# A change to a kernel

A Trainium2 kernel in raw Bass. Each change is traced through the code before it is run; then its result is given, and at the end why.

## The inputs

From the reference program:

~~~python
D_MODEL = 1024
BATCH = 1
SEQ = 256
DEPTH = 2
N_META = 16
HEAD_DIM = 64
N_Q_HEADS = 8
N_KV_HEADS = 2
GROUP = N_Q_HEADS // N_KV_HEADS
ATTN_WIDTH = N_Q_HEADS * HEAD_DIM
KV_WIDTH = N_KV_HEADS * HEAD_DIM
WINDOW = 128
BLOCK = 128
CONV_CH = D_MODEL // 2
CONV_WIDTH = 31
N_BUCKETS = 32
MAX_DISTANCE = 128
D_FF = 2816
N_EXPERTS = 8
TOP_K = 2
D_EXPERT = 1408
N_DENSE = (DEPTH + 1) // 2
N_MOE = DEPTH // 2
ALPHA = (2 * DEPTH) ** 0.25
BETA = (8 * DEPTH) ** -0.25
LN_EPS = 1e-5
Q_END = ATTN_WIDTH
K_END = Q_END + KV_WIDTH
V_END = K_END + KV_WIDTH
GLU_END = V_END + 2 * CONV_CH
GA_END = GLU_END + D_MODEL
GC_END = GA_END + D_MODEL
IN_WIDTH = GC_END
GRID_W = 64
CTX_LEN = 256
N_MIXERS = 2
N_HEADS = 16
HEAD_DIM_2 = D_MODEL // N_HEADS
NA_KH = 8
NA_KW = 16
NA_QCB = NA_KW
NA_KCB = 2 * NA_KW
WA_KV_HEADS = 4
WA_GROUPS = N_HEADS // WA_KV_HEADS
WA_WINDOW = 128
WA_BLOCK = 128
FFN_RES = 0.5
ROPE_BASE = 10000.0
N_MOD = 9
ALPHA_2 = (2 * DEPTH) ** 0.25
NEG_INF = -1e30
def setup_inputs(seed=0):
    out = dict(first_inputs(seed))
    for name, value in second_inputs(seed + 1).items():
        if name != "x":
            out[name + "_2"] = value
    return out
def setup_inputs(seed=0):
    import zlib
    import numpy as np
    out = dict(_drawn_inputs(seed))
    spreads = {}
    factors = {'conv_b': 4.659,
     'conv_ln_g': 14.112,
     'conv_ln_b': 26.286,
     'sinks': 23.664,
     'ctx_2': 121.39,
     'b_mod_2': 7.934,
     'na_rpb_2': 64.0,
     'wa_sinks_2': 143.894,
     'rel_bias': 2.817,
     'c_ctx_2': 3.21}
    for name, (base, spread) in spreads.items():
        noise = np.random.default_rng([zlib.crc32(name.encode()), seed]).standard_normal(out[name].shape)
        drawn = base * np.exp(spread * noise) if base else spread * noise
        out[name] = __import__('jax').numpy.asarray(drawn.astype(out[name].dtype))
    for name, factor in factors.items():
        out[name] = (out[name] * factor).astype(out[name].dtype)
    return out
~~~

## The kernel

This version passes the check below. Parts that the changes do not touch are left out, as marked.

~~~python
import math
from contextlib import ExitStack, nullcontext
import numpy as np
import concourse.bass as bass
import concourse.mybir as mybir
F32 = mybir.dt.float32
F32R = mybir.dt.float32r
U32 = mybir.dt.uint32
ACT = mybir.ActivationFunctionType
ALU = mybir.AluOpType
AX_X = mybir.AxisListType.X
P = 128
D = 1024
KC = D // P
NMETA, SEQ, CTX = 16, 256, 256
L1 = NMETA + SEQ
T2 = SEQ + CTX
TALL = L1 + CTX
# ... lines 19 to 24 left out
KH = D_EXP // P
DOWN_CUT = 6
N_EXP = 8
# ... lines 28 to 33 stand in the diff
PIECES = 2
PIECE_SLOTS = 4
PIECE_W = 1024
# ... lines 37 to 41 left out
BW = 400
# ... lines 43 to 50 left out
V_CLN = V_B + 96
V_CB = V_CLN + 16
V_DW = V_CB + 8
V_BM = V_DW + 2 * KCV * TAPS
V_END = V_BM + 144
def shape_constants():
# ... lines 57 to 59 left out
    t = np.arange(SEQ)
# ... lines 61 to 89 left out
class Phase:
    def __init__(self, name, prev, n_iter, kinds, cols, last):
        self.name, self.n_iter, self.kinds, self.cols, self.n, self.last = name, n_iter, kinds, cols, len(kinds), last
# ... lines 93 to 107 left out
    def evacs(self, kind, i, s):
        if kind == "d":
            return self.d0 + self.kinds[:s].count("d") + i * self.kinds.count("d")
        return self.a0 + s - self.kinds[:s].count("d") + i * (self.n - self.kinds.count("d"))
# ... lines 112 to 132 left out
        before = self.prev if isinstance(i, int) and i == 0 else self
# ... lines 134 to 140 left out
        after = self.n - 1 - max(x for x in range(self.n) if x % BANK_SETS == s)
        assert set(self.kinds[self.n - BANK_SETS:]) == {kind}
        return kind, self.evacs(kind, i, 0) - after
def plan():
    ph = {}
    prev = None
    full, down = [W_STEP] * KH, [D_EXP] * KC
    def add(name, n_iter, kinds, cols=None):
        nonlocal prev
        prev = ph[name] = Phase(name, prev, n_iter, kinds, cols or [W_STEP] * len(kinds), name == "fb1")
# ... lines 151 to 154 left out
    for i in range(2):
        add(f"win{i}", 1, "aaa" + "dddd" + "a" * 8)
        add(f"proj{i}", 1, "dddd")
        add(f"wout{i}", 1, "dddd")
        if i == 0:
            add("ffn", 2, "d" * 19, full + down)
        else:
            add("moe", N_EXP, moe_kinds + "d" * 8, moe_cols + down)
    for i in range(2):
        add(f"fa{i}", 2, "d" * 19, full + down)
        if i == 0:
            add("naqkv", 3, "aaaa")
        else:
            add("waqkv", 1, "aaaaaa")
        add(f"wo{i}", 1, "dddd")
        add(f"fb{i}", 2, "d" * 19, full + down)
    return ph
class Tally:
    def __init__(self, sem):
        self.sem, self.n, self.off = sem, 0, 0
    def inc(self, ins, by=1):
        self.n += by
        ins.then_inc(self.sem, by)
        return ins
    @property
    def value(self):
        return self.n + self.off
def build(nc, ins, out, upto=99):
    ph = plan()
    ctx = ExitStack()
    with ctx:
        def sb(name, shape, dt=F32, where=None):
            return (where or ctx).enter_context(nc.sbuf_tensor(name, shape, dt))
        def sem(name):
            return ctx.enter_context(nc.semaphore(name))
# ... lines 190 to 192 left out
        H = sb("H", [P, KC, TALL])
        UH = sb("UH", [P, KC, TALL], F32R)
        UL = sb("UL", [P, KC, TALL], F32R)
        TMP = sb("TMP", [P, 4, T2])
        MLD = TMP[0:MOD_STEPS, 0:2, :].rearrange("p a (b n) -> p (a b) n", b=2)
        STD = sb("STD", [P, T2])
        RSTD = sb("RSTD", [P, T2])
# ... lines 200 to 205 left out
        ONES = sb("ONES", [P, P])
        ONESC = sb("ONESC", [P, P])
# ... lines 208 to 233 left out
        with ExitStack() as region:
# ... lines 235 to 237 left out
            SB2 = sb("SB2", [P, 4, T2], where=region)
            PT2 = sb("PT2", [P, 2, T2], where=region)
            OS2 = sb("OS2", [P, 4, P], where=region)
        with ExitStack() as region:
            SG = sb("SG", [P, 16, L1], where=region)
            HPAD = sb("HPAD", [P, KCV, TAPS - 1 + L1], where=region)
            CONV = sb("CONV", [P, KCV, L1], where=region)
            QS1 = sb("QS1", [P, 2, L1], where=region)
            VS1 = sb("VS1", [P, 3 * P], where=region)
            SB1 = sb("SB1", [P, 4, L1], where=region)
            PT1 = sb("PT1", [P, 2, 3 * P], where=region)
# ... lines 249 to 252 left out
            with ExitStack() as sub:
                Q1 = sb("Q1", [P, 6, L1], where=sub)
                B1 = [sb(f"B1_{q}", [P, 8, n], where=sub) for q, n in enumerate((NMETA, NMETA + P, L1))]
            with ExitStack() as sub:
                MIXH = sb("MIXH", [P, KC, L1], F32R, sub)
                MIXL = sb("MIXL", [P, KC, L1], F32R, sub)
        PS = [ctx.enter_context(nc.psum_tensor(f"PS{b}", [P, 512], F32)) for b in range(8)]
        bias_rows = nc.dram_tensor("bias_rows", (8, 2, P, BW), F32, kind="Internal").ap()
        rpb_rows = nc.dram_tensor("rpb_rows", (64, RPB_LEN), F32, kind="Internal").ap()
        mod_rows = nc.dram_tensor("mod_rows", (4, MOD_STEPS, 256), F32, kind="Internal").ap()
        na_bias = nc.dram_tensor("na_bias", (8, 2, 64, 2, 2, SEQ), F32, kind="Internal").ap()
        IDENT = CST[:, C_ID:C_ID + P]
        s_const = sem("s_const")
        s_x = sem("s_x")
        s_raw = [sem(f"s_raw{r}") for r in range(RAW_SLOTS)]
        s_hi = sem("s_hi")
        s_lo = sem("s_lo")
        s_pc = sem("s_pc")
        s_mr = [sem(f"s_mr{b}") for b in range(2)]
        s_mrl = sem("s_mrl")
        s_mrt = sem("s_mrt")
        s_mrs = sem("s_mrs")
        s_eva = sem("s_eva")
        s_evd = sem("s_evd")
        s_ms = sem("s_ms")
        s_uh = sem("s_uh")
        s_ul = sem("s_ul")
        s_um = sem("s_um")
# ... lines 281 to 291 left out
        s_dve = sem("s_dve")
# ... lines 293 to 308 left out
        s_rpb = sem("s_rpb")
        s_nas = sem("s_nas")
        s_brow = sem("s_brow")
# ... lines 312 to 317 stand in the diff
        s_rt = sem("s_rt")
        s_gate = sem("s_gate")
        s_gexp = sem("s_gexp")
# ... lines 321 to 329 left out
        U_IDX = {n: k for k, n in enumerate(U_BEFORE)}
        S_BEFORE = ["ffn", "moe", "fa0", "naqkv", "fb0", "fa1", "waqkv", "fb1"]
        S_IDX = {n: k for k, n in enumerate(S_BEFORE)}
        LNS = ["emb", "cv0", "a0", "b0", "cv1", "a1", "b1", "2a0", "2n0", "2b0", "2a1", "2n1", "2b1"]
        LN_IDX = {n: k for k, n in enumerate(LNS)}
        LN_BASE, base = {}, 0
        for n in LNS:
            LN_BASE[n] = base
            base += KCV if n.startswith("cv") else KC
        UM_IDX = {n: k for k, n in enumerate(["fa0", "naqkv", "fb0", "fa1", "waqkv", "fb1"])}
        SIL_BASE, base = {}, 0
        for n in ("win0", "ffn", "win1", "moe", "fa0", "fb0", "fa1", "fb1"):
            SIL_BASE[n] = base
            base += KCV if n.startswith("win") else KH * ph[n].n_iter
        HID_BASE, base = {}, 0
        for n in ("ffn", "moe", "fa0", "fb0", "fa1", "fb1"):
            HID_BASE[n] = base
            base += KH * ph[n].n_iter
        def iterate(eng, p, body):
            if p.last:
                for i in range(p.n_iter):
# ... lines 351 to 362 left out
        for name, nq, groups, inner, values in (
                ("b0", 3, 1, 4, 1), ("b1", 2, 1, 4, 1), ("na", 4, 1, 8, 8), ("wa", 2, 2, 4, 2)):
# ... lines 365 to 420 left out
        def reach(eng, sm, value):
            if not (isinstance(value, int) and value <= 0):
                eng.wait_ge(sm, value)
        def vec(col, n=1):
            return VEC[:, col:col + n]
# ... lines 426 to 430 left out
        def _(sp):
            def load(p, i, s, src):
                if not (p.prev is None and s < RAW_SLOTS):
                    sp.wait_ge(s_lo, p.raw_user(i, s))
                sp.dma_start(RAW[:, s % RAW_SLOTS, 0:p.cols[s]], src).then_inc(s_raw[s % RAW_SLOTS], 16)
# ... lines 436 to 453 left out
            def bias_tiles(layer):
# ... lines 455 to 462 left out
                for q, (q0, nq) in enumerate(((0, NMETA), (NMETA, P), (NMETA + P, P))):
                    nk = q0 + nq
                    pieces = [(0, 0, NMETA)] + ([(1, NMETA, nk - NMETA)] if q else [])
                    for v, k0, n in pieces:
                        src = bass.AP(tensor=bias_rows.tensor, offset=v * P * BW + L1 - q0 + k0,
                                      ap=[[BW - 1, nq], [2 * P * BW, 8], [1, n]])
                        sp.dma_start(B1[q][0:nq, :, k0:k0 + n], src).then_inc(s_b1, 16)
# ... lines 470 to 485 left out
            for i in range(DEPTH):
                experts(f"fa{i}", 2 + N_EXP + 4 * i)
                if i == 0:
                    p = ph["naqkv"]
                    with sp.Fori(0, p.n_iter) as it:
                        for s in range(4):
                            load(p, it, s, ins["w_na"][it * 4 + s])
                else:
                    straight("waqkv", ins["w_wa"])
                straight(f"wo{i}", ins["w_o"][i])
                if i == 0:
# ... lines 497 to 499 left out
                    with sp.Fori(0, a.inner) as it:
# ... lines 501 to 504 left out
                experts(f"fb{i}", 2 + N_EXP + 4 * i + 2)
            sp.wait_ge(s_ln, LN_BASE["2b1"] + KC)
            sp.dma_start(out, H[:, :, NMETA:L1]).then_inc(s_out, 16)
            sp.wait_ge(s_out, 16)
        @block.gpsimd
        def _(pool):
            pool.memset(ONES[:, :], 1.0 / D).then_inc(s_ms, 1)
            pool.memset(ONESC[:, :], 1.0 / CONVC).then_inc(s_ms, 1)
            pool.memset(EPST[:, :], EPS).then_inc(s_ms, 1)
            pool.dma_start(rpb_rows, ins["na_rpb"].to_broadcast([64, RPB_LEN])).then_inc(s_rpb, 16)
            pool.wait_ge(s_rpb, 16)
            for qr in range(4):
                for h in range(16):
                    src = bass.AP(tensor=rpb_rows.tensor,
                                  offset=h * RPB_R * RPB_C + (7 - qr) * RPB_C + 15,
                                  ap=[[RPB_LEN - 1, 64], [RPB_C, 4], [1, 64]])
                    dst = na_bias[h // 2, qr % 2, :, qr // 2, h % 2, :].rearrange("q (r k) -> q r k", r=4)
                    pool.dma_start(dst, src).then_inc(s_nas, 16)
            def stage_queries(a, it, half, src, c0, n):
                reach(pool, s_sc, a.unit0 + it * a.units - (0 if half else a.units // 2))
# ... lines 525 to 530 stand in the diff
                    pool.wait_ge(s_stq, 2 * atts["b1"].it0)
                pool.memset(HPAD[:, :, 0:TAPS - 1], 0.0).then_inc(s_ms, 1)
                a = atts[f"b{i}"]
# ... lines 534 to 539 stand in the diff
                            stage_queries(a, it, half, Q1, 0, L1)
            def modulate(name, ln, layer, idx, n):
                for c in range(KC):
# ... lines 543 to 545 left out
                    for st, (t0, nt) in enumerate(STREAM):
                        if t0 < NMETA + n:
                            last = pool.tensor_scalar(TMP[:, c % 4, t0 - NMETA:t0 - NMETA + nt], H[:, c, t0:t0 + nt],
                                                      mod(layer, idx + 1, c, st), mod(layer, idx, c, st), ALU.mult, ALU.add)
# ... lines 550 to 552 left out
            modulate("fa0", "b1", 0, 0, T2)
            modulate("naqkv", "2a0", 0, 3, T2)
            a = atts["na"]
            pool.wait_ge(s_um, KC * UM_IDX["fb0"])
            pool.wait_ge(s_evd, ph["naqkv"].d0)
            pool.wait_ge(s_stq, 2 * a.it0)
            pool.memset(QS2[:, :, :], 0.0).then_inc(s_zero, 1)
            pool.wait_ge(s_eva, ph["naqkv"].evacs("a", 3, 0))
            pool.wait_ge(s_zero, 3)
            with pool.Fori(0, a.inner) as it:
                for half in range(2):
# ... lines 564 to 566 left out
                    for qt in range(2):
                        nbv = NB[:, qt, half, :].rearrange("p (r k) -> p r k", r=4)
                        last = pool.tensor_tensor(nbv, nbv, mask, ALU.add)
# ... lines 570 to 578 left out
            pool.wait_ge(s_evd, ph["waqkv"].d0)
# ... lines 580 to 587 left out
            pool.wait_ge(s_stq, 2 * (a.it0 + a.groups * a.inner))
            modulate("fb1", "2n1", 1, 6, SEQ)
        @block.tensor
        def _(pe):
# ... lines 592 to 607 left out
            def begin(p, i, s):
                if s >= BANK_SETS or p.n_iter > 1:
                    kind, count = p.bank_user(i, s)
                    pe.wait_ge(s_evd if kind == "d" else s_eva, count)
            def all_evacuated(p):
                if p.a0:
                    pe.wait_ge(s_eva, p.a0)
                if p.d0:
                    pe.wait_ge(s_evd, p.d0)
# ... lines 617 to 636 left out
            def chunks(t, c0, n):
                return lambda k: t[:, k, c0:c0 + n]
            def experts(name, c0, n):
                p = ph[name]
                all_evacuated(p)
                def body(i):
                    s = 0
                    for k in range(KH):
                        pair_step(p, i, s, chunks(UH, c0, n), chunks(UL, c0, n), U_IDX[name] if k == 0 else None)
# ... lines 646 to 649 left out
                    for m in range(KC):
                        begin(p, i, s)
                        for h, ks in enumerate((range(DOWN_CUT), range(DOWN_CUT, KH))):
# ... lines 653 to 657 left out
            def straight(name, c0, n, u=True, ranges=None, xh=UH, xl=UL):
                p = ph[name]
                all_evacuated(p)
# ... lines 661 to 671 stand in the diff
                    pe.wait_ge(s_sq, b0 + c + 1)
                    last = pe.matmul(PS[1][:, 0:n], ones[:, :], TMP[:, c % 4, 0:n], start=(c == 0), stop=(c == cs - 1))
                    last.then_inc(s_sqf, 1)
            def attention(name):
                a = atts[name]
                def values():
                    for v, src in enumerate(a.vsrc):
                        if v >= 2:
                            pe.wait_ge(s_vs, a.kv0 + v - 1)
                        for j, (c, nt) in enumerate(a.vt):
                            last = pe.transpose(PS[3 + v % 2][0:nt, j * P:(j + 1) * P], src[:, c:c + nt], IDENT)
                        last.then_inc(s_vt, 1)
                def scores(it, u, grp):
# ... lines 685 to 689 left out
                    pe.matmul(PS[u % 3][0:nq, 0:nk], a.qs[:, half, q0:q0 + nq], a.keysof(it, grp, k0, nk),
                              start=True, stop=True).then_inc(s_sc, 1)
                def turn(it, u):
                    half, qt, k0, nk, tiles = unit_of(a, u)
                    nq = a.qts[qt][1]
                    pe.wait_ge(s_ex, a.unit0 + it * a.units + u + 1)
                    reach(pe, s_pt, freed(a, it, u, 2))
                    for x, j in enumerate(tiles):
                        c, nt = a.vt[j]
                        last = pe.transpose(PS[3 + u % 2][0:nt, x * P:x * P + nq],
                                            a.sbf[0:nq, u % 4, c - k0:c - k0 + nt], IDENT[0:nq, 0:nq])
                    last.then_inc(s_tp, 1)
                def times_values(it, u, grp):
# ... lines 703 to 706 left out
                    for x, j in enumerate(tiles):
                        nt = a.vt[j][1]
                        last = pe.matmul(PS[5 + u % 2][0:nq, 0:HD], a.pt[0:nt, u % 2, x * P:x * P + nq],
                                         a.valuesof(it, grp, nt, j * P + HD * half),
                                         start=(x == 0), stop=(x == len(tiles) - 1))
                    last.then_inc(s_pv, 1)
                def pair(i, grp, more):
                    it = i + grp * a.inner
                    for u in range(a.units):
                        turn(it, u)
                        later = later_unit(a, it, u + 3, more)
                        if later:
                            scores(*later, grp)
                        times_values(it, u, grp)
                    pe.wait_ge(s_o, a.unit0 + it * a.units + a.units)
                    reach(pe, s_atl, a.it0 + it)
                    for q, (q0, nq) in enumerate(a.qts):
                        last = pe.transpose(PS[7][:, q0:q0 + nq], a.os[0:nq, q, :], IDENT[0:nq, 0:nq])
                    last.then_inc(s_ot, 1)
                values()
                pe.wait_ge(s_vs, a.kv0 + a.values)
                for grp in range(a.groups):
                    for u in range(3):
                        scores(grp * a.inner, u, grp)
                    for loop in pairs_of_heads(pe, a, a.inner - 1):
                        with loop as i:
                            pair(i, grp, True)
                    pair(a.inner - 1, grp, False)
            pe.wait_ge(s_ms, 3)
            pe.wait_ge(s_const, 16 * 10)
# ... lines 737 to 749 stand in the diff
                pe.wait_ge(s_ul, KC * (U_IDX["win0" if i == 0 else "win1"] + 1))
                pe.wait_ge(s_mixl, (KCV + KC) * i + KCV)
                for s in range(p.n):
                    if s >= 2:
                        pe.wait_ge(s_evd, p.evacs("d", 0, s - 1))
                    for b in range(2):
                        groups = [(PS[4 * (s % 2) + 2 * m + b][:, 0:n],
                                   [(k * 256 + m * P, UH[:, 4 * b + k, c0:c0 + n], UL[:, 4 * b + k, c0:c0 + n])
                                    for k in range(KCV)], True, True) for m in range(2)]
                        piece_product(p, 0, s, b, groups)
# ... lines 760 to 766 stand in the diff
                        for k in range(KC):
                            last = pe.matmul(PS[2][:, 8 * t:8 * t + 8], H[:, k, NMETA + t * P:NMETA + (t + 1) * P],
                                             RT[:, k, :], start=(k == 0), stop=(k == KC - 1))
                    last.then_inc(s_rt, 1)
                    pe.wait_ge(s_gate, 2)
                    for t in range(2):
                        for e in range(N_EXP):
                            last = pe.matmul(PS[4 + e // 2][:, (e % 2) * SEQ + t * P:(e % 2) * SEQ + (t + 1) * P],
# ... lines 775 to 779 left out
                nm = "moe" if i else "ffn"
                if i == 1:
                    pe.wait_ge(s_mrl, 16)
                    pe.wait_ge(s_evd, ph["fa0"].d0)
                    for j in range(2):
                        for r in range(4):
# ... lines 786 to 796 stand in the diff
                    with pe.Fori(0, p.n_iter) as it:
                        for s in range(4):
                            pair_step(p, it, s, chunks(UH, NMETA, T2), chunks(UL, NMETA, T2), U_IDX["naqkv"] if s == 0 else None)
                    pe.wait_ge(s_eva, p.evacs("a", 3, 0))
                    attention("na")
                else:
                    p = ph["waqkv"]
                    straight("waqkv", 0, 0, True, [(NMETA, SEQ)] * 4 + [(NMETA, T2)] * 2)
                    pe.wait_ge(s_eva, p.evacs("a", 0, 6))
                    for c in range(10):
                        if c >= 2:
                            pe.wait_ge(s_rope, c - 1)
                        pe.matmul(PS[c % 2][:, 0:SEQ], CST[:, C_PERM:C_PERM + P], QKV[:, c, 0:SEQ],
                                  start=True, stop=True).then_inc(s_rsw, 1)
                    pe.wait_ge(s_rope, 10)
# ... lines 812 to 820 stand in the diff
                             (RB[0:NBUCK, :], ins["rel_bias"]), (RB[NBUCK:NBUCK + 1, :], ins["neg_row"]),
                             (RT[:, :, :], ins["router"]), (CC[:, :, :], ins["cond"])):
                act.dma_start(dst, src).then_inc(s_const, 16)
            for l in range(2):
                act.dma_start(SK1[:, l, :], ins["sinks"][l:l + 1, :].to_broadcast([P, 8])).then_inc(s_const, 16)
            act.dma_start(SK2[:, :], ins["sinks_2"].to_broadcast([P, 16])).then_inc(s_const, 16)
            act.dma_start(H[:, :, 0:L1], ins["tokens"]).then_inc(s_x, 16)
            act.dma_start(H[:, :, L1:TALL], ins["ctx"]).then_inc(s_x, 16)
# ... lines 829 to 840 left out
            def norm(name, src, dst, gcol, c0, n, func=ACT.Identity, u=None):
                b0, cs = LN_BASE[name], (KCV if name.startswith("cv") else KC)
                for c in range(cs):
                    act.wait_ge(s_xc, b0 + c + 1)
                    if b0 + c >= 4:
                        act.wait_ge(s_sqf, b0 + c - 3)
                    act.activation(TMP[:, c % 4, 0:n], src[:, c, c0:c0 + n], ACT.Square).then_inc(s_sq, 1)
                act.wait_ge(s_sqf, b0 + cs)
                act.activation(STD[:, 0:n], PS[1][:, 0:n], ACT.Sqrt, bias=EPST[:, 0:1]).then_inc(s_std, 1)
                lag, make = u or (0, None)
                for c in range(cs + lag):
                    if c < cs:
                        act.wait_ge(s_nrm, b0 + c + 1)
                        act.activation(dst[:, c, c0:c0 + n], src[:, c, c0:c0 + n], func,
                                       bias=vec(gcol + cs + c), scale=vec(gcol + c)).then_inc(s_ln, 1)
                    if c >= lag and make:
                        make(c - lag)
            def plain_u(name, c0, n, ln):
                def make(c):
                    act.wait_ge(s_ln, LN_BASE[ln] + c + 1)
                    act.activation(UH[:, c, c0:c0 + n], H[:, c, c0:c0 + n], ACT.Copy).then_inc(s_uh, 1)
# ... lines 862 to 867 left out
            def scale_h(name, c0, n):
# ... lines 869 to 871 left out
                act.mul(H[:, :, c0:c0 + n], H[:, :, c0:c0 + n], ALPHA).then_inc(s_hs, 1)
            def experts(name, n):
                p = ph[name]
                def body(i):
                    s = 0
                    for k in range(KH):
# ... lines 878 to 884 left out
                        act.wait_ge(s_evd, p.evacs("d", i, s + 1))
# ... lines 886 to 889 left out
                        if p.kinds[s] == "a":
# ... lines 891 to 896 left out
                            act.wait_ge(s_eva, p.evacs("a", i, s + 1))
# ... lines 898 to 913 left out
            def attention(name):
                a = atts[name]
                def exps(it, u):
# ... lines 917 to 923 left out
                    if a.sink:
                        c = 2 * it + half
                        col = SK1[:, a.layer, bass.ds(c, 1)] if name[0] == "b" else SK2[:, bass.ds(c, 1)]
                        last = act.activation(ESK[0:nq, b:b + 1], col[0:nq, :], ACT.Exp, bias=NM[0:nq, b:b + 1])
                    last.then_inc(s_ex, 1)
                def copy_turned(it, u):
                    half, qt, k0, nk, tiles = unit_of(a, u)
                    nq = a.qts[qt][1]
                    reach(act, s_pv, freed(a, it, u, 2))
                    act.wait_ge(s_tp, a.unit0 + it * a.units + u + 1)
                    if nq == P and all(a.vt[j][1] == P for j in tiles):
                        act.activation(a.pt[:, u % 2, 0:len(tiles) * P], PS[3 + u % 2][:, 0:len(tiles) * P],
                                       ACT.Copy).then_inc(s_pt, 1)
                    else:
                        for x, j in enumerate(tiles):
                            nt = a.vt[j][1]
                            last = act.activation(a.pt[0:nt, u % 2, x * P:x * P + nq],
                                                  PS[3 + u % 2][0:nt, x * P:x * P + nq], ACT.Copy)
                        last.then_inc(s_pt, 1)
                def values():
                    for v, dst in enumerate(a.vdst):
# ... lines 945 to 947 left out
                        else:
                            for j, (c, nt) in enumerate(a.vt):
                                last = act.activation(dst[0:nt, j * P:(j + 1) * P], PS[3 + v % 2][0:nt, j * P:(j + 1) * P],
                                                      ACT.Copy)
                        last.then_inc(s_vs, 1)
                def pair(i, grp, more):
                    it = i + grp * a.inner
                    for u in range(a.units):
                        copy_turned(it, u)
                        later = later_unit(a, it, u + 2, more)
                        if later:
                            exps(*later)
                    act.wait_ge(s_ot, a.it0 + it + 1)
                    act.activation(UH[:, bass.ds(it, 1), a.u0 + a.lo:a.u0 + a.hi].rearrange("p a t -> p (a t)"),
                                   PS[7][:, a.lo:a.hi], ACT.Copy).then_inc(s_ath, 1)
                values()
                for grp in range(a.groups):
                    for u in range(2):
                        exps(grp * a.inner, u)
                    for loop in pairs_of_heads(act, a, a.inner - 1):
                        with loop as i:
                            pair(i, grp, True)
                    pair(a.inner - 1, grp, False)
            act.wait_ge(s_const, 16 * 10)
            act.activation(SCF[:, :, :], CC[:, :, :], ACT.Silu).then_inc(s_silc, 1)
# ... lines 973 to 978 left out
            norm("emb", H, H, V_EMB, 0, L1, u=plain_u("win0", 0, L1, "emb"))
            for i in range(DEPTH):
                c0, n = (0, L1) if i == 0 else (NMETA, SEQ)
                p = ph[f"win{i}"]
                for s in range(3):
                    copy_step(p, 0, s, (Q1[:, 2 * s, :], Q1[:, 2 * s + 1, :]), L1, SCALE if s < 2 else 1.0)
                for s in range(3, 7):
                    ahead(p, 0, s, (0,))
                    multiplied(act, p, 0, s)
                    if s >= 5:
                        act.wait_ge(s_evd, p.evacs("d", 0, s - 1))
                    act.activation(TMP[:, s % 2, 0:L1], PS[2 * (s % BANK_SETS) + 1][:, 0:L1], ACT.Sigmoid).then_inc(s_sil, 1)
                    ahead(p, 0, s, (1,))
                for s in range(7, 15):
                    ahead(p, 0, s, (0,))
                    multiplied(act, p, 0, s)
                    for j in range(2):
                        last = act.activation(SG[:, 2 * (s - 7) + j, :], PS[2 * (s % BANK_SETS) + j][:, 0:L1], ACT.Sigmoid)
# ... lines 997 to 999 left out
                norm(f"cv{i}", CONV, CONV, V_CLN + 8 * i, c0, n, ACT.Silu)
                for c in range(KCV):
                    act.wait_ge(s_ln, LN_BASE[f"cv{i}"] + c + 1)
                    act.activation(UH[:, 4 + c, c0:c0 + n], CONV[:, c, c0:c0 + n], ACT.Copy).then_inc(s_mixh, 1)
# ... lines 1004 to 1012 left out
                nm = "moe" if i else "ffn"
# ... lines 1014 to 1031 left out
            for i in range(DEPTH):
                nb = T2 if i == 0 else SEQ
                scale_h(f"fa{i}", NMETA, T2)
                experts(f"fa{i}", T2)
                nm = "waqkv" if i else "naqkv"
# ... lines 1037 to 1062 left out
        def _(dve):
            own = Tally(s_dve)
            def link(ins):
                own.inc(ins)
                dve.wait_ge(s_dve, own.value)
# ... lines 1068 to 1088 left out
            def norm(name, src, c0, n, u=None):
                b0, cs = LN_BASE[name], (KCV if name.startswith("cv") else KC)
                dve.wait_ge(s_mean, LN_IDX[name] + 1)
                for c in range(cs):
                    x = src[:, c, c0:c0 + n]
                    dve.tensor_tensor(x, x, PS[0][:, 0:n], ALU.subtract).then_inc(s_xc, 1)
                dve.wait_ge(s_std, LN_IDX[name] + 1)
                dve.wait_ge(s_sq, b0 + cs)
                link(dve.reciprocal(RSTD[:, 0:n], STD[:, 0:n]))
                lag, make = u or (0, None)
                for c in range(cs + lag):
                    if c < cs:
                        x = src[:, c, c0:c0 + n]
                        dve.tensor_tensor(x, x, RSTD[:, 0:n], ALU.mult).then_inc(s_nrm, 1)
                    if c >= lag and make:
                        make(c - lag)
# ... lines 1105 to 1112 left out
            def experts(name, c0, n, gate=None):
# ... lines 1114 to 1116 left out
                def body(i):
                    s = 0
                    for k in range(KH):
# ... lines 1120 to 1122 left out
                        dve.tensor_tensor(HT[:, k % 2, 0:n], SIL[:, k % 2, 0:n], PS[2 * (s % BANK_SETS) + 1][:, 0:n],
                                          ALU.mult).then_inc(s_evd, 1)
# ... lines 1125 to 1127 left out
                        dve.wait_ge(s_evd, p.evacs("d", i, s + 1))
# ... lines 1129 to 1136 left out
                    for m in range(KC):
# ... lines 1138 to 1143 left out
                        if m == 0:
                            dve.wait_ge(s_evd, p.evacs("d", i, s))
                        if moe:
# ... lines 1147 to 1149 left out
                            dve.tensor_tensor(x, x, HT[:, m % 2, 0:n], ALU.add).then_inc(s_evd, 1)
                        elif gate is None:
                            x = H[:, m, c0:c0 + n]
                            dve.tensor_tensor(x, x, ps[:, 0:n], ALU.add).then_inc(s_evd, 1)
# ... lines 1154 to 1166 left out
            def gated(ps, m, n, gate):
# ... lines 1168 to 1172 left out
                last.then_inc(s_evd, 1)
            def attention(name):
# ... lines 1175 to 1204 left out
                def scaled(it, u):
# ... lines 1206 to 1208 left out
                    if a.sink:
                        link(dve.tensor_tensor(DEN[0:nq, b:b + 1], DEN[0:nq, b:b + 1], ESK[0:nq, b:b + 1], ALU.add))
                    link(dve.reciprocal(RDEN[0:nq, b:b + 1], DEN[0:nq, b:b + 1]))
                    dve.wait_ge(s_pv, a.unit0 + it * a.units + u + 1)
                    dve.tensor_scalar(a.os[0:nq, qt, HD * half:HD * half + HD], PS[5 + u % 2][0:nq, 0:HD],
                                      RDEN[0:nq, b:b + 1], None, ALU.mult).then_inc(s_o, 1)
                def pair(i, grp, more):
                    it = i + grp * a.inner
                    reach(dve, s_ot, a.it0 + it)
                    for u in range(a.units):
                        later = later_unit(a, it, u + 3, more)
# ... lines 1220 to 1230 left out
                for grp in range(a.groups):
                    for u in range(3):
                        biased(grp * a.inner, u)
                    for loop in pairs_of_heads(dve, a, a.inner - 1):
                        with loop as i, looped(i, a.inner - 1, per):
                            pair(i, grp, True)
# ... lines 1237 to 1253 stand in the diff
            link(dve.tensor_scalar(NSK2[:, :], SK2[:, :], -1.0, None, ALU.mult))
            for s in range(AHEAD):
                for h in range(PIECES):
                    low(ph["win0"], 0, s, h)
            norm("emb", H, 0, L1, low_u("win0", 0, L1))
            for i in range(DEPTH):
                c0, n = (0, L1) if i == 0 else (NMETA, SEQ)
                p = ph[f"win{i}"]
                for s in range(3):
                    ahead(p, 0, s)
                dve.wait_ge(s_ms, 4 + i)
                for s in range(3, 7):
                    ahead(p, 0, s, (0,))
                    multiplied(dve, p, 0, s)
                    dve.wait_ge(s_sil, SIL_BASE[f"win{i}"] + s - 2)
                    dve.tensor_tensor(HPAD[:, s - 3, TAPS - 1:TAPS - 1 + L1], PS[2 * (s % BANK_SETS)][:, 0:L1],
                                      TMP[:, s % 2, 0:L1], ALU.mult).then_inc(s_evd, 1)
                    ahead(p, 0, s, (1,))
                dve.wait_ge(s_evd, p.evacs("d", 0, 7))
                for s in range(7, 15):
                    ahead(p, 0, s)
                    conv(i, c0, n, 4 * (s - 7), min(4 * (s - 6), TAPS))
                dve.wait_ge(s_b1, 16 * 5 * (i + 1))
                attention(f"b{i}")
                norm(f"cv{i}", CONV, c0, n)
                for c in range(KCV):
                    dve.wait_ge(s_mixh, (KCV + KC) * i + c + 1)
                    dve.tensor_tensor(UL[:, 4 + c, c0:c0 + n], CONV[:, c, c0:c0 + n],
                                      UH[:, 4 + c, c0:c0 + n].bitcast(F32), ALU.subtract).then_inc(s_mixl, 1)
                p = ph[f"proj{i}"]
                for s in range(4):
                    ahead(p, 0, s, (0,))
                    multiplied(dve, p, 0, s)
                    for m in range(2):
# ... lines 1288 to 1291 left out
                        if m:
                            second.then_inc(s_evd, 1)
                            dve.wait_ge(s_evd, p.evacs("d", 0, s + 1))
                        else:
                            link(second)
                        dve.tensor_tensor(TMP[:, 2 + m, 0:n], TMP[:, 0, 0:n], TMP[:, 1, 0:n], ALU.add).then_inc(s_mix, 1)
                        dve.wait_ge(s_mixh, (KCV + KC) * i + KCV + c + 1)
# ... lines 1299 to 1302 left out
                for s in range(4):
# ... lines 1304 to 1308 left out
                    last.then_inc(s_evd, 1)
                    ahead(p, 0, s, (1,))
                nm = "moe" if i else "ffn"
# ... lines 1312 to 1340 left out
                dve.wait_ge(s_evd, ph[nm].evacs("d", ph[nm].n_iter, 0))
                if i == 1:
# ... lines 1343 to 1348 left out
                    dve.wait_ge(s_dve, own.value)
# ... lines 1350 to 1354 left out
                    dve.wait_ge(s_dve, own.value)
# ... lines 1356 to 1362 left out
            for i in range(DEPTH):
                nb = T2 if i == 0 else SEQ
                experts(f"fa{i}", NMETA, T2, (i, 2))
                dve.wait_ge(s_evd, ph[f"fa{i}"].evacs("d", 2, 0))
                nm = "waqkv" if i else "naqkv"
# ... lines 1368 to 1374 left out
                else:
                    for s in range(6):
                        ahead(p, 0, s)
                    dve.wait_ge(s_eva, p.evacs("a", 0, 6))
                    for c in range(10):
# ... lines 1380 to 1383 left out
                        dve.tensor_tensor(x, x, TMP[:, c % 2, 0:SEQ], ALU.add).then_inc(s_rope, 1)
                    attention("wa")
                p = ph[f"wo{i}"]
                dve.wait_ge(s_hs, S_IDX[nm] + 1)
                for s in range(4):
# ... lines 1389 to 1397 left out
                    last.then_inc(s_evd, 1)
# ... lines 1399 to 1401 left out
                dve.wait_ge(s_evd, ph[f"fb{i}"].evacs("d", 2, 0))
# ... lines 1403 to 1475 left out
def kernel(**inputs):
# ... lines 1477 to 1480 left out
    ins = {k: nc.dram_tensor(f"in_{k}", a.shape, F32, kind="ExternalInput").ap() for k, a in arrays.items()}
# ... lines 1482 to 1486 left out
~~~

## The check

Each version is built for the chip and then run in the instruction-level simulator with its race detector on. The run must end, and the outputs must be finite and agree with the reference within bounds. A version can fail by a data race, a semaphore race, a deadlock, NaN or inf, wrong values, a read of memory that it has not written, or a refusal by the build. The simulator fills memory that was never written with NaN and refuses most reads of bytes that still belong to an earlier tile.

## Change 1, to the kernel above

~~~diff
--- before.py
+++ after.py
@@ -28,6 +28,7 @@
 CONVC = 512
 KCV = CONVC // P
 TAPS = 31
+DVE_CONV = 3
 NBUCK = 32
 NEG = -1e30
 RAW_SLOTS = 4
@@ -312,6 +313,7 @@
         s_browd = sem("s_browd")
         s_b1 = sem("s_b1")
         s_cv = sem("s_cv")
+        s_pcv = sem("s_pcv")
         s_mix = sem("s_mix")
         s_mixh = sem("s_mixh")
         s_mixl = sem("s_mixl")
@@ -525,6 +527,21 @@
                 r = slice(HD * half, HD * half + HD)
                 pool.tensor_copy(a.qs[r, half, 0:n], src[r, bass.ds(it, 1), c0:c0 + n]
                                  .rearrange("p a t -> p (a t)")).then_inc(s_stq, 1)
+            def conv(layer, c0, n):
+                pool.wait_ge(s_evd, ph[f"win{layer}"].evacs("d", 0, 7))
+                chunks = range(DVE_CONV, KCV)
+                taps0 = layer * TAPS * len(chunks)
+                for w in range(TAPS):
+                    for x, c in enumerate(chunks):
+                        src = HPAD[:, c, c0 + w:c0 + w + n]
+                        y = CONV[:, c, c0:c0 + n]
+                        tap = vec(V_DW + (layer * KCV + c) * TAPS + w)
+                        if w == 0:
+                            last = pool.tensor_scalar(y, src, tap, vec(V_CB + 4 * layer + c), ALU.mult, ALU.add)
+                        else:
+                            pool.wait_ge(s_pcv, taps0 + (w - 1) * len(chunks) + x + 1)
+                            last = pool.scalar_tensor_tensor(y, src, tap, y, ALU.mult, ALU.add)
+                        last.then_inc(s_pcv, 1)
             for i in range(DEPTH):
                 if i == 1:
                     pool.wait_ge(s_pc, ph["win1"].p0)
@@ -534,6 +551,10 @@
                 pool.memset(QS1[:, :, :], 0.0).then_inc(s_zero, 1)
                 pool.wait_ge(s_eva, ph[f"win{i}"].evacs("a", 0, 3))
                 pool.wait_ge(s_zero, i + 1)
+                c0, n = (0, L1) if i == 0 else (NMETA, SEQ)
+                pool.wait_ge(s_ms, 4 + i)
+                conv(i, c0, n)
+                pool.wait_ge(s_pcv, (i + 1) * TAPS * (KCV - DVE_CONV))
                 for loop in pairs_of_heads(pool, a, a.inner):
                     with loop as it:
                         for half in range(2):
@@ -661,11 +682,10 @@
                 for s in range(p.n):
                     cc, nn = ranges[s] if ranges else (c0, n)
                     pair_step(p, 0, s, chunks(xh, cc, nn), chunks(xl, cc, nn), U_IDX[name] if u and s == 0 else None)
-            def norm(name, src, ones, c0, n, waits):
+            def norm(name, src, ones, c0, n, sm, there):
                 b0, cs = LN_BASE[name], (KCV if name.startswith("cv") else KC)
-                for sm, v in waits:
-                    pe.wait_ge(sm, v)
                 for c in range(cs):
+                    pe.wait_ge(sm, there(c))
                     last = pe.matmul(PS[0][:, 0:n], ones[:, :], src[:, c, c0:c0 + n], start=(c == 0), stop=(c == cs - 1))
                 last.then_inc(s_mean, 1)
                 for c in range(cs):
@@ -737,13 +757,14 @@
             pe.matmul(PS[0][0:8, 0:BW], RB[:, :], OHT[:, 0:BW], start=True, stop=True).then_inc(s_brow, 1)
             pe.matmul(PS[1][0:8, 0:BW], RB[:, :], OHT[:, BW:2 * BW], start=True, stop=True).then_inc(s_brow, 1)
             pe.wait_ge(s_brow, 4)
-            norm("emb", H, ONES, 0, L1, [(s_x, 32)])
+            norm("emb", H, ONES, 0, L1, s_x, lambda c: 32)
             for i in range(DEPTH):
                 c0, n = (0, L1) if i == 0 else (NMETA, SEQ)
                 straight(f"win{i}", 0, L1)
                 pe.wait_ge(s_eva, ph[f"win{i}"].evacs("a", 0, 15))
                 attention(f"b{i}")
-                norm(f"cv{i}", CONV, ONESC, c0, n, [(s_cv, KCV * (i + 1))])
+                pe.wait_ge(s_pcv, (i + 1) * TAPS * (KCV - DVE_CONV))
+                norm(f"cv{i}", CONV, ONESC, c0, n, s_cv, lambda c: DVE_CONV * (i + 1))
                 p = ph[f"proj{i}"]
                 all_evacuated(p)
                 pe.wait_ge(s_atl, atts[f"b{i}"].it0 + 4)
@@ -760,7 +781,7 @@
                 p = ph[f"wout{i}"]
                 pe.wait_ge(s_mixl, (KCV + KC) * (i + 1))
                 straight(f"wout{i}", c0, n, False, None, MIXH, MIXL)
-                norm(f"a{i}", H, ONES, c0, n, [(s_evd, ph[f"wout{i}"].evacs("d", 0, 4))])
+                norm(f"a{i}", H, ONES, c0, n, s_evd, lambda c: ph[f"wout{i}"].evacs("d", 0, c // 2 + 1))
                 if i == 1:
                     pe.wait_ge(s_ln, LN_BASE["a1"] + KC)
                     for t in range(2):
@@ -786,11 +807,11 @@
                             last = pe.transpose(PS[3 + j][:, r * MOD_STEPS:(r + 1) * MOD_STEPS],
                                                 MLD[:, r, j * P:(j + 1) * P], IDENT[0:MOD_STEPS, 0:MOD_STEPS])
                     last.then_inc(s_mrt, 1)
-                norm(f"b{i}", H, ONES, c0, n, [(s_evd, ph[nm].evacs("d", ph[nm].n_iter, 0))])
+                norm(f"b{i}", H, ONES, c0, n, s_evd, lambda c: ph[nm].evacs("d", ph[nm].n_iter, 0) - KC + c + 1)
             for i in range(DEPTH):
                 nb = T2 if i == 0 else SEQ
                 experts(f"fa{i}", NMETA, T2)
-                norm(f"2a{i}", H, ONES, NMETA, T2, [(s_evd, ph[f"fa{i}"].evacs("d", 2, 0))])
+                norm(f"2a{i}", H, ONES, NMETA, T2, s_evd, lambda c: ph[f"fa{i}"].evacs("d", 2, 0) - KC + c + 1)
                 if i == 0:
                     p = ph["naqkv"]
                     all_evacuated(p)
@@ -812,9 +833,9 @@
                     attention("wa")
                 pe.wait_ge(s_atl, atts["na" if i == 0 else "wa"].it0 + 8)
                 straight(f"wo{i}", NMETA, nb, False)
-                norm(f"2n{i}", H, ONES, NMETA, nb, [(s_evd, ph[f"wo{i}"].evacs("d", 0, 4))])
+                norm(f"2n{i}", H, ONES, NMETA, nb, s_evd, lambda c: ph[f"wo{i}"].evacs("d", 0, c // 2 + 1))
                 experts(f"fb{i}", NMETA, nb)
-                norm(f"2b{i}", H, ONES, NMETA, nb, [(s_evd, ph[f"fb{i}"].evacs("d", 2, 0))])
+                norm(f"2b{i}", H, ONES, NMETA, nb, s_evd, lambda c: ph[f"fb{i}"].evacs("d", 2, 0) - KC + c + 1)
         @block.scalar
         def _(act):
             for dst, src in ((CST[:, :], ins["consts"]), (VEC[:, :], ins["vectors"]), (OHT[:, :], ins["onehot"]),
@@ -1237,17 +1258,17 @@
                     pair(a.inner - 1, grp, False)
             def conv(layer, c0, n, lo, hi):
                 for w in range(lo, hi):
-                    for c in range(KCV):
+                    for c in range(DVE_CONV):
                         x = HPAD[:, c, c0 + w:c0 + w + n]
                         y = CONV[:, c, c0:c0 + n]
                         tap = vec(V_DW + (layer * KCV + c) * TAPS + w)
                         if w == 0:
                             own.inc(dve.tensor_scalar(y, x, tap, vec(V_CB + 4 * layer + c), ALU.mult, ALU.add))
                         elif w < TAPS - 1:
-                            dve.wait_ge(s_dve, own.value - KCV + 1)
+                            dve.wait_ge(s_dve, own.value - DVE_CONV + 1)
                             own.inc(dve.scalar_tensor_tensor(y, x, tap, y, ALU.mult, ALU.add))
                         else:
-                            dve.wait_ge(s_dve, own.value - KCV + 1 + c)
+                            dve.wait_ge(s_dve, own.value - DVE_CONV + 1 + c)
                             dve.scalar_tensor_tensor(y, x, tap, y, ALU.mult, ALU.add).then_inc(s_cv, 1)
             dve.wait_ge(s_const, 16 * 10)
             own.inc(dve.tensor_scalar(NSK1[:, :, :], SK1[:, :, :], -1.0, None, ALU.mult))
~~~

### Trace

1. Hunks in order.
   - `DVE_CONV = 3`: new constant, with KCV = 4.
   - `s_pcv`: new semaphore.
   - Pool `conv`: reads HPAD and VEC, writes CONV chunk 3, increments `s_pcv`.
   - Pool main loop: waits `s_ms`, runs `conv`, waits `s_pcv`, then stages queries.
   - PE `norm`: one wait per chunk instead of a wait list; writes PS[0].
   - Call sites: emb, cv, a, b, 2a, 2n and 2b pass a semaphore and a per-chunk threshold.
   - DVE `conv`: three chunks, with lags based on DVE_CONV.

2. Pool counts. `chunks = range(3, 4)`, so one chunk with x = 0.
   - Layer 0: w=0 needs no wait; w=1 waits 1, w=15 waits 15, w=30 waits 30. The total is 31.
   - Layer 1: `taps0` = 31; w=1 waits 32, w=30 waits 61. The total is 62.
   - The outer waits `(i + 1) * TAPS * (KCV - DVE_CONV)` give 31 and 62.
   - Only Pool increments `s_pcv`, and each tap waits for the previous write of y. The chain is exact.

3. Are the Pool's operands there?
   - `evacs("d", 0, 7)` is d0 + 4, so all four HPAD body writes by DVE have landed.
   - The pad columns come from the Pool memset, the fourth `s_ms` increment (fifth in layer 1). `pool.wait_ge(s_ms, 4 + i)` matches.
   - VEC arrives under `s_const`. Pool has no printed wait on it here, but DVE waits `16 * 10` before any `s_evd`, so the order carries over.
   - Layer 1 reads columns 16+30 to 16+30+256 = 302, exactly the width 30 + 272.

4. Are the operands legal? Everything is fp32 in SBUF on full partitions, with no PSUM operand; tap and bias are [P,1] pointers. Pool already uses `tensor_scalar` with two pointer scalars in `modulate`. `scalar_tensor_tensor` on this engine is new in the printed lines. The Trainium skill neither forbids nor lists it for GPSIMD; its refusal rule for GPSIMD is about PSUM operands. A residual doubt remains for the build.

5. DVE `conv` lag. After w=0 the tally is v+3.
   - w=1, c=0 waits v+1 (chunk 0 done); c=1 has tally v+4 and waits v+2; c=2 waits v+3.
   - At w=30 the tally stands still, and the waits are value-2, -1 and -0 for c = 0, 1, 2, the three results of w=29.
   - `s_cv` gains 3 per layer, and PE asks for `DVE_CONV * (i + 1)` = 3, then 6. These agree.

6. Is CONV chunk 3 guarded after Pool writes it? PE waits `s_pcv` before the cv matmuls. DVE subtracts only after `s_mean`, and ACT squares after `s_xc`. On reuse in layer 1, the last layer 0 readers are ACT (`s_mixh`) and DVE (`s_mixl`). DVE waits `s_mixh`; PE waits `s_mixl` before proj0; Pool waits `s_pc` for win1 and then `s_evd` of win1. That path closes the write-after-read.

7. Can Pool's new position cause a cycle? Pool now waits for DVE steps 3 to 6 before staging. DVE reaches those before `attention`, and nothing printed in steps 0 to 14 of win waits on `s_stq`. The Pool convolution needs only earlier work, so staging is late but not blocked. The layer 1 memset of HPAD follows Pool's own `s_pcv` wait of 31, so its earlier reads are complete too.

8. PE `norm` thresholds.
   - wout and wo have kinds "dddd", one increment per step over two chunks. c=0,1 wait d0+1; c=6,7 wait d0+4.
   - Experts end in eight "d" steps. c=0 waits total-7, the m=0 evacuation; c=7 waits the total.
   - H chunk c is therefore final when read, taking evacuation m to own chunk m; the printed `x = H[:, m, c0:c0 + n]` does.

9. Does PE overwrite PS[0] early? The removed wait also protected that bank.
   - For wout, banks are `PS[2 * (s % BANK_SETS)]` and its neighbour. The value of BANK_SETS is left out; eight banks in pairs fit four sets. Step 0 then owns PS[0], and c=0 waits for step 0.
   - For the 19-step experts phases, KH = 11, so down steps are s = 11 to 18, and s=16 (m=5) falls on set 0. The c=0 wait covers only m=0, and `begin` for s=18 covers only s=14. This looks like an unordered overwrite of a bank DVE still reads at m=5.

10. Is there another path for m=5? PE's weight pieces come partly from DVE's `low`. PIECES = 2 and PIECE_SLOTS = 4 hold two steps, so DVE cannot prepare more than two ahead. The printed pattern is `ahead(p, 0, s, (0,))`, evacuate, `ahead(p, 0, s, (1,))`. With AHEAD = 2, half 1 of step 18 is prepared after the evacuation of step 16. PE's m=7 product needs that half before norm begins. The skill calls the VectorE queue strict FIFO, with the next op not starting until the pipe empties, so the PS[0] read at m=5 lies before that `low` completes. This corrects the suspicion in step 9. The experts' own `ahead` lines and AHEAD are left out, so the closure rests on the slot count and the printed pattern.

11. PS[1] and later chunks. Matmuls into PS[1] wait `s_sq`, which follows `s_xc`, which follows `s_mean` after c=7; by then every evacuation is over. The waits inside the open PS[0] group do not disturb it, as no other PE matmul comes between and only the first has start.

12. Weighing. No count is wrong, and no cycle was found. The riskiest new access is the norm's first PS[0] write while the experts' last evacuations run. What appears to close it is the two-step piece ring, which makes PE's last down step wait for DVE work queued behind the m=5 evacuation. A race there is the main alternative, followed by a refusal of the new Pool instruction. The forecast is a pass with moderate confidence.

Verdict before the run: it passes the check (chance of passing: 68 in 100).

### Result

The version was refused by the build.

~~~text
ValueError: I-1312: Engine Pool is invalid for TensorScalarPtr instruction. Must be DVE. A scalar_tensor_tensor runs only on the Vector engine (DVE), and the compiler refuses the program. Use nc.vector.scalar_tensor_tensor
  line 1504, in kernel: build(nc, ins, out)
  line 511, in build: @block.gpsimd
  line 556, in _: conv(i, c0, n)
  line 543, in conv: last = pool.scalar_tensor_tensor(y, src, tap, y, ALU.mult, ALU.add)
~~~

## Trying a fix

The message refuses `scalar_tensor_tensor` on Pool: the build accepts it only on the Vector engine. Step 4 left this as a doubt without settling it. The call is in the `else` branch of the new Pool `conv`, which serves taps w = 1 to 30 of chunk 3. The `tensor_scalar` of w = 0 is built first and is not refused; `modulate` already uses that form on Pool. A repair that keeps chunk 3 on Pool must supply multiply and add as two instructions, with a place for the product and a wait or an explicit drain between them. Moving chunk 3 back to DVE would undo the change. `RSTD` can hold the product: its printed users are the DVE norms before and after the convolution. No other printed Pool line makes this call.

~~~diff
--- before.py
+++ after.py
@@ -315,4 +315,5 @@
         s_cv = sem("s_cv")
         s_pcv = sem("s_pcv")
+        s_pml = sem("s_pml")
         s_mix = sem("s_mix")
         s_mixh = sem("s_mixh")
@@ -540,6 +541,8 @@
                             last = pool.tensor_scalar(y, src, tap, vec(V_CB + 4 * layer + c), ALU.mult, ALU.add)
                         else:
-                            pool.wait_ge(s_pcv, taps0 + (w - 1) * len(chunks) + x + 1)
-                            last = pool.scalar_tensor_tensor(y, src, tap, y, ALU.mult, ALU.add)
+                            pool.wait_ge(s_pcv, taps0 + w * len(chunks) + x)
+                            pool.tensor_scalar(RSTD[:, 0:n], src, tap, None, ALU.mult).then_inc(s_pml, 1)
+                            pool.wait_ge(s_pml, (layer * (TAPS - 1) + w - 1) * len(chunks) + x + 1)
+                            last = pool.tensor_tensor(y, y, RSTD[:, 0:n], ALU.add)
                         last.then_inc(s_pcv, 1)
             for i in range(DEPTH):
~~~

Both replacements are forms that Pool already runs. `s_pml` reaches 30 and then 60, while `s_pcv` keeps 31 and 62. Each product waits for the previous add, and each add for its product. DVE next writes `RSTD` after `s_std`, which follows PE's wait on `s_pcv`. The risks are a left-out use of `RSTD` during the convolution and the experts' PS[0] overlap of steps 9 and 10, which the refusal may have hidden. A pass is more likely than not. Chance of passing: 71 in 100.

The patched version passed the check.

The run confirms that the split removes the refusal and that the check finds no race over `RSTD` or PS[0]; the patched version was not run on a chip. The patch cures the fault for the check and keeps chunk 3 on Pool. It gives up the fused tap: 61 Pool instructions per layer replace 31. "Both replacements are forms that Pool already runs" is too wide: no earlier printed Pool `tensor_scalar` has `None` as second scalar. "Moving chunk 3 back to DVE would undo the change" is too wide as well: it would undo the move to Pool, and the per-chunk `norm` waits would stay.

## Why change 1 failed

The rule comes from the build: a `scalar_tensor_tensor` runs only on the Vector engine, and the call on Pool is refused while the `@block.gpsimd` body is traced. The message names no shape, dtype or semaphore count. Before the change the DVE `conv` made this call for all four chunks, and the build accepted it there.

On a chip. The build refuses this version, so no program exists and nothing reaches a chip.

The trace in hindsight. Step 4 reached the right line, noted that "`scalar_tensor_tensor` on this engine is new in the printed lines", and then left it as "a residual doubt". It judged legality by memory, dtype and partitions, and its one precedent, `tensor_scalar` in `modulate`, covers only the `w == 0` call. Step 12 then ranked a possible PS[0] race above a refusal that, if real, happens on every build.

Step 10 rests on `AHEAD = 2`, which is not printed, as the step itself says. It is weaker than worded where it takes the pipe to empty before each next op, although the Trainium skill's page "VectorE: DVE Perf Modes" says that a next op which is not held starts earlier. The patched version leaves the `norm` waits as the change set them and passed, so the race detector found no PS[0] race there. The run does not show that step 10's path is the one that orders it. The counts in steps 2, 5 and 8 recount correctly.

To carry over. When a change moves work to another engine, check each instruction by name for that engine: a legal `tensor_scalar` on Pool says nothing about `scalar_tensor_tensor`. An unsettled engine check belongs ahead of possible races, because a refusal comes on every build.
